# A change to a kernel

A Trainium2 kernel in Tile. Each change is traced through the code before it is run; then its result is given, and at the end why.

## The inputs

From the reference program:

~~~python
D_MODEL = 2048
BATCH = 1
SEQ = 512
DEPTH = 1
MIX_WIDTH = D_MODEL
HG_DK = 128
HG_DV = 128
HG_HEADS = (MIX_WIDTH // 2) // HG_DV
HG_K = HG_HEADS * HG_DK
HG_V = HG_HEADS * HG_DV
GDN_DK = 128
GDN_DV = 128
GDN_HEADS = (MIX_WIDTH - HG_V) // GDN_DV
GDN_K = GDN_HEADS * GDN_DK
GDN_V = GDN_HEADS * GDN_DV
CONV_W = 4
CHUNK = 64
D_FF = 4 * D_MODEL
N_DIR = 2
EPS = 1e-6
IN_SPLITS = (HG_K, HG_K, HG_K, HG_V, HG_V,
             GDN_K, GDN_K, GDN_V, GDN_V,
             N_DIR * GDN_HEADS, N_DIR * GDN_HEADS)
IN_COLS = sum(IN_SPLITS)
kernel_name = "hymba_style_hgrn2_gated_deltanet_encoder_layer"
_first_inputs = setup_inputs
_narrow_inputs = setup_inputs
~~~

The reference program's inputs, by name, type and shape:

~~~text
x: float32 [1, 512, 2048]
norm1_w: float32 [1, 2048]
w_in: float32 [1, 2048, 9248]
hg_lb_logits_fwd: float32 [2, 1024]
hg_lb_logits_bwd: float32 [2, 1024]
hg_norm_w: float32 [1, 128]
gdn_conv_w: float32 [1, 4, 3072]
gdn_a_log: float32 [1, 2, 8]
gdn_dt_bias: float32 [1, 2, 8]
gdn_norm_w: float32 [1, 128]
w_out: float32 [1, 2048, 2048]
norm2_w: float32 [1, 2048]
w_mlp_in: float32 [1, 2048, 8192]
w_mlp_out: float32 [1, 8192, 2048]
final_norm_w: float32 [2048]
~~~

## The kernel

This version passes the check below.

~~~python
from contextlib import ExitStack
import concourse.bass as bass
from concourse import mybir
from concourse._compat import with_exitstack
from concourse.masks import make_identity
F32 = mybir.dt.float32
F32R = mybir.dt.float32r
I32 = mybir.dt.int32
AF = mybir.ActivationFunctionType
ALU = mybir.AluOpType
AX = mybir.AxisListType
PSUM = bass.MemoryType.PSUM
DRAM = bass.MemoryType.DRAM
P = 128
T = 512
NT = T // P
D = 2048
KT = D // P
FF = 4 * D
HD = 128
NH = 8
EPS = 1e-6
BIG = 1e30
DK_SCALE = HD ** -0.5
HQ, HFF, HFB, HI, HG, GQ, GK, GV, GZ, GB = (i * 1024 for i in range(10))
@with_exitstack
def encoder_layer_kernel(ctx, tc, x, norm1_w, w_in, lb_fwd, lb_bwd, hg_norm_w, conv_w,
                         a_log, dt_bias, gdn_norm_w, w_out, norm2_w, w_mlp_in, w_mlp_out,
                         final_norm_w, out, dbg=None):
    nc = tc.nc
    act, dve, pool, pe, sp = nc.scalar, nc.vector, nc.gpsimd, nc.tensor, nc.sync
    x = x[0]
    w_in, w_out, w_mlp_in, w_mlp_out = w_in[0], w_out[0], w_mlp_in[0], w_mlp_out[0]
    out = out[0]
    def show(name, ap):
        if dbg and name in dbg:
            sp.dma_start(dbg[name], ap)
    def after(later, first):
        tc.add_manual_dep(getattr(later, "ins", later), getattr(first, "ins", first).name,
                          mybir.DependencyInfo(mybir.DependencyClass.NoSync, mybir.DependencyReason.DATA),
                          reason="issue order")
    const = ctx.enter_context(tc.tile_pool(name="const", bufs=1))
    big = ctx.enter_context(tc.tile_pool(name="big", bufs=1))
    wp = ctx.enter_context(tc.tile_pool(name="wp", bufs=1))
    small = ctx.enter_context(tc.tile_pool(name="small", bufs=2))
    psp = ctx.enter_context(tc.tile_pool(name="psp", bufs=2, space=PSUM))
    psm = ctx.enter_context(tc.tile_pool(name="psm", bufs=6, space=PSUM))
    dram = ctx.enter_context(tc.tile_pool(name="dram", bufs=1, space=DRAM))
    RAW_BUFS, HL_BUFS = 3, 3
    SUB_RATE = 800.0
    def bank(name):
        return psm.tile([P, 512], F32, tag="mx", name=name)
    def pbank(name):
        return psp.tile([P, 512], F32, tag="pj", name=name)
    def split(raw, name):
        wh = wp.tile([P, 1024], F32R, tag="wh", name="wh_" + name, bufs=HL_BUFS)
        wl = wp.tile([P, 1024], F32R, tag="wl", name="wl_" + name, bufs=HL_BUFS)
        act.activation(wh, raw, AF.Copy)
        dve.tensor_tensor(wl, raw, wh.bitcast(F32), ALU.subtract)
        return wh, wl
    def load_cols(w, k0, c0, name):
        with tc.high_priority():
            raw = wp.tile([P, 1024], F32, tag="raw", name="raw_" + name, bufs=RAW_BUFS)
            ld = sp.dma_start(raw.rearrange("p (k c) -> p k c", c=P),
                              w[k0 * P:(k0 + 8) * P, c0:c0 + P].rearrange("(k p) c -> p k c", p=P))
            if name.startswith("gk0"):
                after(ld, x_last)
            wh, wl = split(raw, name)
        return wh.rearrange("p (k c) -> p k c", c=P), wl.rearrange("p (k c) -> p k c", c=P)
    def load_rows(w, k0, c0, name):
        with tc.high_priority():
            raw = wp.tile([P, 1024], F32, tag="raw", name="raw_" + name, bufs=RAW_BUFS)
            sp.dma_start(raw.rearrange("p (k c) -> p k c", c=512),
                         w[k0 * P:(k0 + 2) * P, c0:c0 + 512].rearrange("(k p) c -> p k c", p=P))
            wh, wl = split(raw, name)
        return wh.rearrange("p (k c) -> p k c", c=512), wl.rearrange("p (k c) -> p k c", c=512)
    def mm3(ps, ah, al, bh, bl, start, stop):
        pe.matmul(ps, ah, bh, start=start, stop=False)
        pe.matmul(ps, ah, bl, start=False, stop=False)
        return pe.matmul(ps, al, bh, start=False, stop=stop)
    def project(w, c0, rh, rl, name, width=P, between=None):
        ps = pbank("pj_" + name)
        for half in range(2):
            if width == P:
                wh, wl = load_cols(w, half * 8, c0, f"{name}_{half}")
            else:
                with tc.high_priority():
                    raw = wp.tile([P, 1024], F32, tag="raw", name=f"raw_{name}_{half}", bufs=RAW_BUFS)
                    rv = raw.rearrange("p (k c) -> p k c", c=P)
                    pool.memset(rv, 0.0)
                    ld = sp.dma_start(rv[:, :, 0:width], w[half * 1024:(half + 1) * 1024,
                                                           c0:c0 + width].rearrange("(k p) c -> p k c", p=P))
                    after(ld, x_last)
                    wh, wl = split(raw, f"{name}_{half}")
                wh = wh.rearrange("p (k c) -> p k c", c=P)
                wl = wl.rearrange("p (k c) -> p k c", c=P)
            for quarter in range(2):
                for j in range(quarter * 4, quarter * 4 + 4):
                    k = half * 8 + j
                    if between is not None:
                        between(k)
                    mm3(ps, wh[:, j], wl[:, j], rh[:, k], rl[:, k], k == 0, k == KT - 1)
                yield ps
    x_in = [big.tile([P, 2, D], F32, tag=tg, name="x_" + tg) for tg in ("B00", "B10")]
    xs = [x_in[t // 2][:, t % 2] for t in range(NT)]
    with tc.high_priority():
        for t in range(NT):
            for i in range(2):
                x_last = sp.dma_start(xs[t][:, i * 1024:(i + 1) * 1024],
                                      x[t * P:(t + 1) * P, i * 1024:(i + 1) * 1024])
    ident = const.tile([P, P], F32, name="ident")
    make_identity(nc, ident)
    eps_c = const.tile([P, 1], F32, name="eps_c")
    dve.memset(eps_c, EPS)
    mhalf = const.tile([P, 1], F32, name="mhalf")
    dve.memset(mhalf, -0.5)
    phalf = const.tile([P, 1], F32, name="phalf")
    dve.memset(phalf, 0.5)
    vec = const.tile([P, 66], F32, name="vec")
    N1, N2, LBF, LBB, HGN, GDN = 0, 16, 32, 48, 64, 65
    ph1 = ExitStack()
    c1 = ph1.enter_context(tc.tile_pool(name="c1", bufs=1))
    wk = ph1.enter_context(tc.tile_pool(name="wk", bufs=1))
    WK_BUFS = 20
    def work(name):
        return wk.tile([P, 512], F32, tag="w", name=name, bufs=WK_BUFS)
    def v4(ap):
        return ap.rearrange("p (n t) -> p n t", t=P)
    convc = c1.tile([P, 96], F32, name="convc")
    lbc = c1.tile([P, 4, 8], F32, name="lbc")
    def small_vectors():
        rows = work("vrows")
        act.dma_start(rows[0:16, 0:P], norm1_w[0].rearrange("(k p) -> k p", p=P))
        act.dma_start(rows[16:32, 0:P], norm2_w[0].rearrange("(k p) -> k p", p=P))
        act.dma_start(rows[32:48, 0:P], lb_fwd.rearrange("r (k p) -> (r k) p", p=P))
        act.dma_start(rows[48:64, 0:P], lb_bwd.rearrange("r (k p) -> (r k) p", p=P))
        act.dma_start(rows[64:65, 0:P], hg_norm_w)
        act.dma_start(rows[65:66, 0:P], gdn_norm_w)
        act.dma_start(rows[0:96, P:2 * P], conv_w[0].rearrange("w (k p) -> (w k) p", p=P))
        pv = bank("pvec")
        pe.transpose(out=pv[:, 0:66], in_=rows[0:66, 0:P], identity=ident[0:66, 0:66])
        pe.transpose(out=pv[:, 128:224], in_=rows[0:96, P:2 * P], identity=ident[0:96, 0:96])
        dve.tensor_copy(vec, pv[:, 0:66])
        dve.tensor_copy(convc, pv[:, 128:224])
    def lower_bounds():
        mx = small.tile([P, 8], F32, name="lbmx")
        e0 = small.tile([P, 8], F32, name="lbe0")
        e1 = small.tile([P, 8], F32, name="lbe1")
        for d, base in ((0, LBF), (1, LBB)):
            l0, l1 = vec[:, base:base + 8], vec[:, base + 8:base + 16]
            dve.tensor_tensor(mx, l0, l1, ALU.max)
            dve.tensor_tensor(e0, l0, mx, ALU.subtract)
            dve.tensor_tensor(e1, l1, mx, ALU.subtract)
            act.activation(e0, e0, AF.Exp)
            act.activation(e1, e1, AF.Exp)
            dve.tensor_tensor(e1, e0, e1, ALU.add)
            dve.reciprocal(e1, e1)
            dve.tensor_tensor(lbc[:, 2 * d], e0, e1, ALU.mult)
            dve.tensor_scalar(lbc[:, 2 * d + 1], lbc[:, 2 * d], -1.0, 1.0, ALU.mult, ALU.add)
    hh = big.tile([P, KT, T], F32R, tag="A0", name="hh")
    hl = big.tile([P, KT, T], F32R, tag="A1", name="hl")
    def rms_scale(ss, n, width, name, post=None):
        r = small.tile([P, n], F32, name="rs_" + name, tag=f"rs{n}", bufs=4)
        dve.tensor_scalar(r, ss, 1.0 / width, EPS, ALU.mult, ALU.add)
        return r, pool.tensor_tensor(r, r, mhalf.to_broadcast([P, n]), ALU.pow)
    def row_norms():
        for t in range(NT):
            ss = small.tile([P, 4], F32, name=f"ss1_{t}", tag="ss1")
            for q in range(4):
                junk = work(f"sq_{t}_{q}")
                xq = xs[t][:, q * 512:(q + 1) * 512]
                if q % 2 == 0:
                    act.activation(junk, xq, AF.Square, accum_out=ss[:, q:q + 1])
                else:
                    dve.scalar_tensor_tensor(junk, xq, 1.0, xq, ALU.mult, ALU.mult, accum_out=ss[:, q:q + 1])
            s1 = small.tile([P, 1], F32, name=f"s1_{t}", tag="s1")
            dve.tensor_reduce(s1, ss, AX.X, ALU.add)
            r, last_pow = rms_scale(s1, 1, D, f"n1_{t}")
            dve.tensor_scalar(xs[t], xs[t], r, None, ALU.mult)
        return last_pow
    def h_transposes(ks):
        bs = [bank(f"tr1_{k}") for k in ks]
        for t in range(NT):
            for k, ps in zip(ks, bs):
                pe.transpose(out=ps[:, t * P:(t + 1) * P], in_=xs[t][:, k * P:(k + 1) * P], identity=ident)
        for k, ps in zip(ks, bs):
            act.activation(hh[:, k], ps, AF.Copy, scale=vec[:, N1 + k:N1 + k + 1])
            dve.scalar_tensor_tensor(hl[:, k], ps, vec[:, N1 + k:N1 + k + 1], hh[:, k].bitcast(F32),
                                     ALU.mult, ALU.subtract)
    ctx.enter_context(tc.manual_schedule(engines={mybir.EngineType.PE}))
    with tc.high_priority():
        small_vectors()
        x_pow = row_norms()
    tris = v4(work("tris"))
    up, lo, zero = tris[:, 0], tris[:, 1], tris[:, 2]
    upi = c1.tile([P, P], I32, name="upi")
    loi = c1.tile([P, P], I32, name="loi")
    neg_up = c1.tile([P, P], F32, name="neg_up")
    neg_lo = c1.tile([P, P], F32, name="neg_lo")
    pos_lo = c1.tile([P, P], F32, name="pos_lo")
    rst = c1.tile([P, T], F32, name="rst")
    def tri(dst, src, fill, lower, strict=False):
        s = -1 if lower else 1
        pool.affine_select(dst, src, pattern=[[s, P]], compare_op=ALU.is_gt if strict else ALU.is_ge,
                           fill=fill, base=0, channel_multiplier=-s)
    one = c1.tile([P, P], F32, name="one")
    def masks():
        pool.memset(one, 1.0)
        pool.memset(zero, 0.0)
        tri(up, one, 0.0, False)
        tri(lo, one, 0.0, True)
        dve.tensor_copy(upi, up)
        dve.tensor_copy(loi, lo)
        tri(neg_up, zero, -BIG, False)
        tri(neg_lo, zero, -BIG, True)
        tri(pos_lo, zero, BIG, True)
        pool.memset(rst, 1.0)
        pool.memset(rst[:, 0:T:32], 0.0)
    masks()
    CF64, CF128, WBF, SFX, CB64, CB128, WAB, PFX, TOTF, TOTB = range(10)
    beta = c1.tile([P, NT, 16], F32, name="beta")
    cum = c1.tile([P, 10, NT, 8], F32, name="cum")
    gdec = c1.tile([P, 6, NT, 8], F32, name="gdec")
    EGF, EGB, KSF, KSB, DLF, DLB = range(6)
    gc_rows = dram.tile([16, T], F32, name="gc_rows")
    def decays():
        yield "ba"
        pba = banks_of.pop("ba")
        ba = work("ba")
        act.activation(ba[0:32, :], pba[0:32, :], AF.Copy)
        yield 1
        pn = bank("pban")
        for n in range(NT):
            pe.transpose(out=pn[:, n * 32:(n + 1) * 32], in_=ba[0:32, n * P:(n + 1) * P],
                         identity=ident[0:32, 0:32])
        nat = pn[:, 0:128].rearrange("p (n c) -> p n c", c=32)
        act.activation(beta, nat[:, :, 0:16], AF.Sigmoid)
        dtb = small.tile([P, 16], F32, name="dtb")
        nal = small.tile([P, 16], F32, name="nal")
        sp.dma_start(dtb, dt_bias.rearrange("o d h -> o (d h)").to_broadcast([P, 16]))
        sp.dma_start(nal, a_log.rearrange("o d h -> o (d h)").to_broadcast([P, 16]))
        ebase = small.tile([P, 1], F32, name="ebase")
        dve.memset(ebase, 2.718281828459045)
        after(pool.tensor_tensor(nal, ebase.to_broadcast([P, 16]), nal, ALU.pow), x_pow)
        tw = work("sp")
        t5 = tw[:, 0:5 * 64].rearrange("p (i n c) -> p i n c", i=5, c=16)
        xa, e, s, s2, acc = (t5[:, i] for i in range(5))
        b16 = dtb.unsqueeze(1).to_broadcast([P, NT, 16])
        dve.tensor_tensor(xa, nat[:, :, 16:32], b16, ALU.add)
        dve.tensor_scalar(e, xa, -1.0, None, ALU.mult)
        dve.tensor_tensor(e, e, xa, ALU.min)
        act.activation(e, e, AF.Exp)
        dve.tensor_scalar(s, e, 2.0, None, ALU.add)
        dve.reciprocal(s, s)
        dve.tensor_tensor(s, e, s, ALU.mult)
        dve.tensor_tensor(s2, s, s, ALU.mult)
        dve.tensor_scalar(acc, s2, 1.0 / 17, None, ALU.mult)
        for c in (15, 13, 11, 9, 7, 5, 3):
            dve.scalar_tensor_tensor(acc, acc, 1.0 / c, s2, ALU.add, ALU.mult)
        dve.scalar_tensor_tensor(acc, acc, 1.0, s, ALU.add, ALU.mult)
        dve.tensor_scalar(xa, xa, 0.0, None, ALU.max)
        dve.scalar_tensor_tensor(acc, acc, 2.0, xa, ALU.mult, ALU.add)
        dve.tensor_scalar(nal, nal, -1.0, None, ALU.mult)
        g = c1.tile([P, NT, 16], F32, name="g")
        dve.tensor_tensor(g, acc, nal.unsqueeze(1).to_broadcast([P, NT, 16]), ALU.mult)
        show("beta", beta.rearrange("p n c -> p (n c)"))
        show("g", g.rearrange("p n c -> p (n c)"))
        yield 4
        cw = [work("cm0"), work("cm1")]
        cm = [v4(cw[0])[:, i] for i in range(4)] + [v4(cw[1])[:, i] for i in range(4)]
        upb, lob, wbf, wab, ups, los = cm[:6]
        pool.tensor_copy(upb, up)
        pool.memset(upb[0:64, 64:128], 0.0)
        pool.tensor_copy(lob, lo)
        pool.memset(lob[64:128, 0:64], 0.0)
        tri(los, one, 0.0, True, strict=True)
        tri(ups, one, 0.0, False, strict=True)
        pool.tensor_copy(wbf, upb)
        pool.tensor_scalar(wbf[0:64, 0:64], los[0:64, 0:64], -1.0, None, ALU.mult)
        pool.tensor_copy(wab, lob)
        pool.tensor_scalar(wab[64:128, 64:128], ups[64:128, 64:128], -1.0, None, ALU.mult)
        pc = bank("pcum")
        for i, (m, d) in enumerate(((upb, 0), (up, 0), (wbf, 0), (los, 0), (lob, 1), (lo, 1), (wab, 1),
                                    (ups, 1), (one, 0), (one, 1))):
            pe.matmul(pc[:, i * 32:(i + 1) * 32], m, g[:, :, d * 8:(d + 1) * 8], start=True, stop=True)
        dve.tensor_copy(cum, pc[:, 0:320].rearrange("p (i n h) -> p i n h", i=10, h=8))
        for i, j in ((EGF, CF128), (EGB, CB128), (KSF, SFX), (KSB, PFX), (DLF, TOTF), (DLB, TOTB)):
            act.activation(gdec[:, i], cum[:, j], AF.Exp)
        for d, m in ((0, upb), (1, lob)):
            pr = bank(f"prow{d}")
            for n in range(NT):
                pe.matmul(pr[0:8, n * P:(n + 1) * P], g[:, n, d * 8:(d + 1) * 8], m, start=True, stop=True)
            rw = work(f"rowsb{d}")
            act.activation(rw[0:8, :], pr[0:8, :], AF.Copy)
            sp.dma_start(gc_rows[d * 8:(d + 1) * 8, :], rw[0:8, :])
        show("cum", cum.rearrange("p i n h -> p (i n h)"))
        yield 0
    def conv_silu(ps, ch, name):
        y = work("cv_" + name)
        w = [convc[:, 24 * j + ch:24 * j + ch + 1] for j in range(4)]
        act.activation(y, ps, AF.Copy, scale=w[2])
        dve.scalar_tensor_tensor(y[:, 2:T], ps[:, 0:T - 2], w[0], y[:, 2:T], ALU.mult, ALU.add)
        dve.scalar_tensor_tensor(y[:, 1:T], ps[:, 0:T - 1], w[1], y[:, 1:T], ALU.mult, ALU.add)
        dve.scalar_tensor_tensor(y[:, 0:T - 1], ps[:, 1:T], w[3], y[:, 0:T - 1], ALU.mult, ALU.add)
        act.activation(y, y, AF.Silu)
        return y
    k_sp = dram.tile([NH, P, T], F32, name="k_sp")
    m_sp = dram.tile([P, 64, 64], F32, name="m_sp")
    c_sp = dram.tile([2, NH, NT, 64, 64], F32, name="c_sp")
    x_sp = dram.tile([P, 64, 64], F32, name="x_sp")
    xt_sp = dram.tile([P, 64, 64], F32, name="xt_sp")
    ccol = c1.tile([P, 2, NT, 8], F32, name="ccol")
    ssk = c1.tile([P, NT, 8], F32, name="ssk")
    def bcast_rows(d, h, name):
        gb = work(name)
        sp.dma_start(gb, gc_rows[d * 8 + h:d * 8 + h + 1, :].to_broadcast([P, T]))
        return gb
    def decay_matrix(gb, wa, wb, mask, sign, h):
        for n in range(NT):
            for half, w in ((0, wa), (1, wb)):
                c = n * P + half * 64
                dve.scalar_tensor_tensor(gb[:, c:c + 64], gb[:, c:c + 64], cum[:, w, n, h:h + 1],
                                         mask[:, half * 64:half * 64 + 64], ALU.subtract, ALU.add)
        act.activation(gb, gb, AF.Exp, scale=sign)
    def delta_first(h):
        yield f"gk{h}"
        k = conv_silu(banks_of.pop(f"gk{h}"), NH + h, f"k{h}")
        sp.dma_start(k_sp[h], k)
        yield 2
        yield ("decays",)
        gbs = [bcast_rows(d, h, f"gb1_{d}_{h}") for d in range(2)]
        decay_matrix(gbs[0], CF128, CF64, pos_lo, -1.0, h)
        decay_matrix(gbs[1], WAB, CB64, neg_lo, 1.0, h)
        yield 2
        G = bank(f"G{h}")
        for n in range(NT):
            c = slice(n * P, (n + 1) * P)
            pe.matmul(G[:, c], k[:, c], k[:, c], start=True, stop=True)
        junk = work(f"junk{h}")
        for n in range(NT):
            c = slice(n * P, (n + 1) * P)
            dve.scalar_tensor_tensor(junk[:, c], G[:, c], 1.0, ident, ALU.mult, ALU.mult,
                                     accum_out=ssk[:, n, h:h + 1])
        rk2 = small.tile([P, NT], F32, name=f"rk2_{h}", tag="rk2")
        dve.tensor_scalar(rk2, ssk[:, :, h], EPS, None, ALU.add)
        dve.reciprocal(rk2, rk2)
        nck = small.tile([P, 2, NT], F32, name=f"nck_{h}", tag="nck")
        for d in range(2):
            dve.tensor_tensor(ccol[:, d, :, h], beta[:, :, d * 8 + h], rk2, ALU.mult)
            dve.tensor_scalar(nck[:, d], ccol[:, d, :, h], -1.0, None, ALU.mult)
        for d in range(2):
            gb = gbs[d]
            for n in range(NT):
                c = slice(n * P, (n + 1) * P)
                dve.scalar_tensor_tensor(gb[:, c], G[:, c], nck[:, d, n:n + 1], gb[:, c], ALU.mult, ALU.mult)
            p0 = d * 64 + h * 8
            g4 = v4(gb)
            for a in range(2):
                r = slice(a * 64, a * 64 + 64)
                sp.dma_start(m_sp[p0 + a:p0 + 8:2].rearrange("n r c -> r n c"), g4[r, :, r])
            sp.dma_start(c_sp[d, h].rearrange("n r c -> r n c"), g4[64:128, :, 0:64])
        yield 0
    def substitution():
        Y = big.tile([P, 64, 64], F32, tag="B10", name="Y")
        prod = wk.tile([P, 1024], F32, name="prod")
        with tc.high_priority():
            sp.dma_start(Y[0:64], m_sp[0:64])
            sp.dma_start(Y[64:128], m_sp[64:128])
        for j in range(1, 63):
            n = 63 - j
            pv = prod[:, 0:n * j].rearrange("p (i c) -> p i c", c=j)
            dve.tensor_tensor(pv, Y[:, j:j + 1, 0:j].to_broadcast([P, n, j]),
                              Y[:, j + 1:64, j:j + 1].to_broadcast([P, n, j]), ALU.mult)
            dve.tensor_tensor(Y[:, j + 1:64, 0:j], Y[:, j + 1:64, 0:j], pv, ALU.add)
            yield 2 * (n * j + 70)
        pool.memset(Y.rearrange("p r c -> p (r c)")[:, 0:4096:65], 1.0)
        sp.dma_start(x_sp, Y)
        for q in range(8):
            xt = work(f"xt{q}")
            xv = xt.rearrange("p (c r) -> p c r", r=64)
            act.activation(xv, Y[:, :, q * 8:(q + 1) * 8].rearrange("p r c -> p c r"), AF.Copy)
            sp.dma_start(xt_sp[:, q * 8:(q + 1) * 8, :], xv)
        yield 0
    mixh = big.tile([P, NH, T], F32, tag="B00", name="mixh")
    def head_norm(o, qcol, wcol, dst, name):
        o4 = v4(o)
        ss = small.tile([P, NT], F32, name="oss_" + name, tag="oss")
        on = work("on_" + name)
        for n in range(NT):
            act.activation(v4(on)[:, n], o4[:, n], AF.Square, accum_out=ss[:, n:n + 1])
        r = small.tile([P, NT], F32, name="orr_" + name, tag="orr")
        if qcol is None:
            dve.tensor_scalar(r, ss, DK_SCALE * DK_SCALE / HD, EPS, ALU.mult, ALU.add)
            pool.tensor_tensor(r, r, mhalf.to_broadcast([P, NT]), ALU.pow)
            dve.tensor_scalar(r, r, DK_SCALE, None, ALU.mult)
        else:
            dve.tensor_tensor(r, qcol, qcol, ALU.mult)
            dve.tensor_tensor(r, r, ss, ALU.mult)
            dve.tensor_scalar(r, r, 1.0 / HD, EPS, ALU.mult, ALU.add)
            pool.tensor_tensor(r, r, mhalf.to_broadcast([P, NT]), ALU.pow)
            dve.tensor_tensor(r, r, qcol, ALU.mult)
        dve.tensor_tensor(v4(on), o4, r.unsqueeze(2).to_broadcast([P, NT, P]), ALU.mult)
        yield 3
        act.activation(dst, transpose4(on, "on_" + name), AF.Copy, scale=wcol)
    def transpose4(src, name):
        pt = bank("tr_" + name)
        for n in range(NT):
            pe.transpose(out=pt[:, n * P:(n + 1) * P], in_=src[:, n * P:(n + 1) * P], identity=ident)
        return pt
    amf = c1.tile([P, NT, P], F32, name="amf")
    amb = c1.tile([P, NT, P], F32, name="amb")
    pool.memset(amf, 0.0)
    pool.memset(amb, 0.0)
    def b32(ap):
        return ap.rearrange("p (b j) -> p b j", j=32)
    def pairs(ap, j):
        return ap.rearrange("p (m two j) -> p m two j", two=2, j=j)
    class Direction:
        pass
    def hgrn_gates(h, d, pf, q):
        lbv, oml = lbc[:, 2 * d, h:h + 1], lbc[:, 2 * d + 1, h:h + 1]
        s1, s2 = work(f"s1_{d}_{h}"), work(f"s2_{d}_{h}")
        act.activation(s1, pf, AF.Sigmoid)
        act.activation(s2, pf, AF.Sigmoid, scale=-1.0)
        act.activation(s1, s1, AF.Ln, scale=oml, bias=lbv)
        c, cr, cl = work(f"c_{d}_{h}"), work(f"cr_{d}_{h}"), work(f"cl_{d}_{h}")
        if d == 0:
            dve.tensor_tensor_scan(c, rst, s1, 0.0, ALU.mult, ALU.add)
        else:
            dve.tensor_tensor_scan(c[:, ::-1], rst, s1[:, ::-1], 0.0, ALU.mult, ALU.add)
        ref = 15 if d == 0 else 16
        last = 31 if d == 0 else 0
        c32 = b32(c)
        dve.tensor_tensor(b32(cr), c32, c32[:, :, ref:ref + 1].to_broadcast([P, 16, 32]), ALU.subtract)
        dve.tensor_tensor(b32(cl), c32, c32[:, :, last:last + 1].to_broadcast([P, 16, 32]), ALU.subtract)
        r = Direction()
        r.d = d
        r.first, r.second = (0, 1) if d == 0 else (1, 0)
        r.dl32 = small.tile([P, 16], F32, name=f"dl32_{d}_{h}", tag="dl32", bufs=4)
        act.activation(s1, cr, AF.Exp)
        act.activation(cr, cr, AF.Exp, scale=-1.0)
        act.activation(cl, cl, AF.Exp, scale=-1.0)
        act.activation(r.dl32, c32[:, :, last], AF.Exp)
        act.activation(c, c, AF.Exp)
        dve.tensor_tensor(s1, q, s1, ALU.mult)
        dve.scalar_tensor_tensor(cr, s2, oml, cr, ALU.mult, ALU.mult)
        dve.tensor_tensor(c, q, c, ALU.mult)
        dve.scalar_tensor_tensor(cl, s2, oml, cl, ALU.mult, ALU.mult)
        r.qp, r.kp, r.qi, r.ks = s1, cr, c, cl
        return r
    def hgrn_extend(h, r, size, dl, name):
        n = T // (2 * size)
        dl2 = dl.rearrange("p (m two) -> p m two", two=2)
        qv, kv = pairs(r.qi, size), pairs(r.ks, size)
        dve.tensor_tensor(qv[:, :, r.second], qv[:, :, r.second],
                          dl2[:, :, r.first:r.first + 1].to_broadcast([P, n, size]), ALU.mult)
        dve.tensor_tensor(kv[:, :, r.first], kv[:, :, r.first],
                          dl2[:, :, r.second:r.second + 1].to_broadcast([P, n, size]), ALU.mult)
        out_dl = small.tile([P, n], F32, name=f"{name}_{r.d}_{h}", tag=name, bufs=4)
        dve.tensor_tensor(out_dl, dl2[:, :, 0], dl2[:, :, 1], ALU.mult)
        return out_dl
    def hgrn_scores_32(h, r):
        r.A = bank(f"A_{r.d}_{h}")
        for n in range(NT):
            b = n * P
            pe.matmul(r.A[:, b:b + P], r.kp[:, b:b + P], r.qp[:, b:b + P], start=True, stop=True)
            for a in range(2):
                s0, t0 = 64 * a + 32 * r.first, 64 * a + 32 * r.second
                pe.matmul(r.A[s0:s0 + 32, b + t0:b + t0 + 32], r.ks[:, b + s0:b + s0 + 32],
                          r.qi[:, b + t0:b + t0 + 32], start=True, stop=True)
        r.dl64 = hgrn_extend(h, r, 32, r.dl32, "dl64")
    def hgrn_scores_64(h, r):
        s0, t0 = 64 * r.first, 64 * r.second
        for n in range(NT):
            b = n * P
            pe.matmul(r.A[s0:s0 + 64, b + t0:b + t0 + 64], r.ks[:, b + s0:b + s0 + 64],
                      r.qi[:, b + t0:b + t0 + 64], start=True, stop=True)
        dve.copy_predicated((amf, amb)[r.d], (upi, loi)[r.d].unsqueeze(1).to_broadcast([P, NT, P]), v4(r.A))
        r.dl128 = hgrn_extend(h, r, 64, r.dl64, "dl128")
    def hgrn_states(h, r, v):
        KV = bank(f"KV_{r.d}_{h}")
        order = (0, 1, 2) if r.d == 0 else (3, 2, 1)
        for n in order:
            c = slice(n * P, (n + 1) * P)
            pe.matmul(KV[:, c], r.kn[:, c], v[:, c], start=True, stop=True)
        r.S = work(f"S_{r.d}_{h}")
        prev = None
        for n in order:
            c = slice(n * P, (n + 1) * P)
            if prev is None:
                act.activation(r.S[:, c], KV[:, c], AF.Copy)
            else:
                dve.scalar_tensor_tensor(r.S[:, c], r.S[:, prev], r.dl128[:, n:n + 1], KV[:, c], ALU.mult, ALU.add)
            prev = c
    def hgrn_keys(h, r):
        kps = transpose4(r.ks, f"ks_{r.d}_{h}")
        r.kn = work(f"kn_{r.d}_{h}")
        act.activation(r.kn, kps, AF.Copy)
    def hgrn_head(h):
        yield f"hq{h}"
        pq = banks_of.pop(f"hq{h}")
        q = work(f"hq{h}")
        act.activation(q, pq, AF.Sigmoid)
        dve.tensor_tensor(q, q, pq, ALU.mult)
        yield f"hff{h}"
        f = hgrn_gates(h, 0, banks_of.pop(f"hff{h}"), q)
        yield f"hfb{h}"
        b = hgrn_gates(h, 1, banks_of.pop(f"hfb{h}"), q)
        yield 1
        hgrn_scores_32(h, f)
        yield 1
        hgrn_scores_64(h, f)
        yield f"hi{h}"
        vT = work(f"vT{h}")
        act.activation(vT, banks_of.pop(f"hi{h}"), AF.Copy)
        hgrn_keys(h, f)
        hgrn_scores_32(h, b)
        yield 1
        v = work(f"vn{h}")
        act.activation(v, transpose4(vT, f"v{h}"), AF.Copy)
        hgrn_scores_64(h, b)
        yield 1
        hgrn_states(h, f, v)
        yield 1
        hgrn_keys(h, b)
        at = work(f"at{h}")
        dve.tensor_tensor(v4(at), amf, amb, ALU.add)
        yield 1
        hgrn_states(h, b, v)
        yield 1
        o = bank(f"o{h}")
        for n in range(NT):
            c = slice(n * P, (n + 1) * P)
            pe.matmul(o[:, c], at[:, c], v[:, c], start=(n == 0), stop=False, skip_group_check=True)
            if n > 0:
                pe.matmul(o[:, c], f.qi[:, c], f.S[:, (n - 1) * P:n * P], start=False, stop=(n == 3),
                          skip_group_check=True)
        yield 1
        for n in range(NT - 1):
            c = slice(n * P, (n + 1) * P)
            pe.matmul(o[:, c], b.qi[:, c], b.S[:, (n + 1) * P:(n + 2) * P], start=False, stop=True,
                      skip_group_check=True)
        yield from head_norm(o, None, vec[:, HGN:HGN + 1], mixh[:, h], f"hg{h}")
        yield 0
    def delta_second(h):
        k = work(f"kr{h}")
        sp.dma_start(k, k_sp[h])
        tf = wk.tile([P, NT, P], F32, name=f"tf{h}", tag="tf", bufs=2)
        tb = wk.tile([P, NT, P], F32, name=f"tb{h}", tag="tb", bufs=2)
        pool.memset(tf[64:128, :, 0:64], 0.0)
        pool.memset(tb[0:64, :, 64:128], 0.0)
        ex = wk.tile([P, NT, 64], F32, name=f"ex{h}", tag="ex", bufs=1)
        cc = wk.tile([P, 2, NT, 64], F32, name=f"cc{h}", tag="cc", bufs=1)
        pf0, pb0 = h * 8, 64 + h * 8
        blk = lambda d_, p_: d_[p_:p_ + 8 - (p_ % 8):2].rearrange("n r c -> r n c")
        sp.dma_start(tf[0:64, :, 0:64], blk(xt_sp, pf0))
        sp.dma_start(tf[64:128, :, 64:128], blk(xt_sp, pf0 + 1))
        sp.dma_start(tb[0:64, :, 0:64], blk(x_sp, pb0))
        sp.dma_start(tb[64:128, :, 64:128], blk(x_sp, pb0 + 1))
        sp.dma_start(ex[0:64], blk(x_sp, pf0))
        sp.dma_start(ex[64:128], blk(xt_sp, pb0 + 1))
        for d in range(2):
            sp.dma_start(cc[64:128, d], c_sp[d, h].rearrange("n r c -> r n c"))
        df, db = bcast_rows(0, h, f"gb2_0_{h}"), bcast_rows(1, h, f"gb2_1_{h}")
        yield f"gq{h}"
        q = conv_silu(banks_of.pop(f"gq{h}"), h, f"q{h}")
        b, a = slice(64, 128), slice(0, 64)
        ym = bank(f"ym{h}")
        for n in range(NT):
            pe.matmul(ym[a, n * 64:n * 64 + 64], cc[b, 0, n], tf[b, n, b], start=True, stop=True)
            pe.matmul(ym[a, 256 + n * 64:256 + n * 64 + 64], cc[b, 1, n], ex[b, n], start=True, stop=True)
        ys = work(f"ys{h}")
        act.activation(ys[a, :], ym[a, :], AF.Copy)
        decay_matrix(df, CF64, WBF, neg_up, 1.0, h)
        decay_matrix(db, WAB, CB64, neg_lo, 1.0, h)
        yield 2
        kps = transpose4(k, f"gk{h}")
        ksf, ksb = work(f"ksf{h}"), work(f"ksb{h}")
        col4 = lambda ap: ap.unsqueeze(2).to_broadcast([P, NT, P])
        dve.tensor_tensor(v4(ksf), v4(kps), col4(gdec[:, KSF, :, h]), ALU.mult)
        dve.tensor_tensor(v4(ksb), v4(kps), col4(gdec[:, KSB, :, h]), ALU.mult)
        cols = small.tile([P, 6, NT], F32, name=f"cols{h}", tag="cols")
        rk, irk, af, cef, ceb, rq = (cols[:, i] for i in range(6))
        dve.tensor_scalar(rk, ssk[:, :, h], EPS, None, ALU.add)
        pool.tensor_tensor(irk, rk, phalf.to_broadcast([P, NT]), ALU.pow)
        pool.tensor_tensor(rk, rk, mhalf.to_broadcast([P, NT]), ALU.pow)
        dve.tensor_tensor(af, beta[:, :, h], rk, ALU.mult)
        dve.scalar_tensor_tensor(cef, ccol[:, 0, :, h], -1.0, gdec[:, EGF, :, h], ALU.mult, ALU.mult)
        dve.tensor_scalar(ceb, gdec[:, EGB, :, h], -1.0, None, ALU.mult)
        cb = ccol[:, 1, :, h]
        yield 1
        zm = bank(f"zm{h}")
        for n in range(NT):
            pe.matmul(zm[a, n * 64:n * 64 + 64], ex[a, n], ys[a, n * 64:n * 64 + 64], start=True, stop=True)
            pe.matmul(zm[b, n * 64:n * 64 + 64], ys[a, 256 + n * 64:256 + n * 64 + 64], tb[a, n, a],
                      start=True, stop=True)
        act.activation(tf[a, :, b], zm[a, 0:256].rearrange("p (n c) -> p n c", c=64), AF.Copy)
        act.activation(tb[b, :, a], zm[b, 0:256].rearrange("p (n c) -> p n c", c=64), AF.Copy)
        yield f"gv{h}"
        vT = conv_silu(banks_of.pop(f"gv{h}"), 2 * NH + h, f"v{h}")
        Pt = bank(f"Pt{h}")
        for n in range(NT):
            c = slice(n * P, (n + 1) * P)
            pe.matmul(Pt[:, c], k[:, c], q[:, c], start=True, stop=True)
        dve.tensor_tensor(df, df, Pt, ALU.mult)
        dve.tensor_tensor(db, db, Pt, ALU.mult)
        q2 = work(f"q2{h}")
        act.activation(q2, q, AF.Square)
        yield 2
        pss = bank(f"pss{h}")
        for n in range(NT):
            pe.matmul(pss[:, n:n + 1], q2[:, n * P:(n + 1) * P], one[:, 0:1], start=True, stop=True)
        dve.tensor_scalar(rq, pss[:, 0:NT], EPS, None, ALU.add)
        pool.tensor_tensor(rq, rq, mhalf.to_broadcast([P, NT]), ALU.pow)
        dve.tensor_scalar(rq, rq, DK_SCALE, None, ALU.mult)
        vps = transpose4(vT, f"gv{h}")
        rvf, rvb = work(f"rvf{h}"), work(f"rvb{h}")
        dve.tensor_tensor(v4(rvf), v4(vps), col4(af), ALU.mult)
        dve.tensor_tensor(v4(rvb), v4(vps), col4(irk), ALU.mult)
        yield 2
        o = bank(f"go{h}")
        stb = [bank(f"st{d}_{h}") for d in range(2)]
        oi = [work(f"oi{d}_{h}") for d in range(2)]
        S = [None, None]
        for i in range(NT):
            R, V, cs = [None, None], [None, None], [None, None]
            for d in range(2):
                n = i if d == 0 else NT - 1 - i
                c = cs[d] = slice(n * P, (n + 1) * P)
                st, rv = stb[d], (rvf, rvb)[d]
                if i == 0:
                    R[d] = rv[:, c]
                    continue
                pe.matmul(st[:, 0:128], k[:, c], S[d], start=True, stop=True)
                pe.matmul(st[:, 128:256], q[:, c], S[d], start=True, stop=True)
                R[d] = wk.tile([P, P], F32, name=f"R{d}_{i}_{h}", tag="R", bufs=3)
                dve.scalar_tensor_tensor(R[d], st[:, 0:128], (cef, ceb)[d][:, n:n + 1], rv[:, c],
                                         ALU.mult, ALU.add)
                act.activation(oi[d][:, c], st[:, 128:256], AF.Copy,
                               scale=gdec[:, (EGF, EGB)[d], n, h:h + 1])
            if i > 0:
                yield 1
            for d in range(2):
                n = i if d == 0 else NT - 1 - i
                pe.matmul(stb[d][:, 256:384], (tf, tb)[d][:, n], R[d], start=True, stop=True)
                V[d] = wk.tile([P, P], F32, name=f"V{d}_{i}_{h}", tag="V", bufs=3)
                act.activation(V[d], stb[d][:, 256:384], AF.Copy, scale=1.0 if d == 0 else cb[:, n:n + 1])
            yield 1
            if i < NT - 1:
                for d in range(2):
                    n = i if d == 0 else NT - 1 - i
                    st = stb[d]
                    pe.matmul(st[:, 384:512], (ksf, ksb)[d][:, cs[d]], V[d], start=True, stop=True)
                    Sn = wk.tile([P, P], F32, name=f"S{d}_{i}_{h}", tag="S", bufs=5)
                    if i == 0:
                        dve.tensor_copy(Sn, st[:, 384:512])
                    else:
                        dve.scalar_tensor_tensor(Sn, S[d], gdec[:, (DLF, DLB)[d], n, h:h + 1], st[:, 384:512],
                                                 ALU.mult, ALU.add)
                    S[d] = Sn
            for d in range(2):
                pe.matmul(o[:, cs[d]], (df, db)[d][:, cs[d]], V[d], start=(i == 0 and d == 0), stop=True,
                          skip_group_check=True)
            if i < NT - 1:
                yield 1
        osb = work(f"osb{h}")
        dve.tensor_tensor(osb[:, 128:512], o[:, 128:512], oi[0][:, 128:512], ALU.add)
        act.activation(osb[:, 0:128], o[:, 0:128], AF.Copy)
        dve.tensor_tensor(osb[:, 0:384], osb[:, 0:384], oi[1][:, 0:384], ALU.add)
        yield from head_norm(osb, rq, vec[:, GDN:GDN + 1], mix["g"][:, h], f"gd{h}")
        yield 0
    def gate(name, dst):
        yield name
        pz = banks_of.pop(name)
        s = work("gt_" + name)
        act.activation(s, pz, AF.Silu)
        yield ("head", name)
        dve.tensor_tensor(dst(), dst(), s, ALU.mult)
        yield 0
    banks_of, done, mix = {}, set(), {}
    running = []
    class Job:
        def __init__(self, gen, name):
            self.gen, self.name, self.wait, self.need = gen, name, 0, None
        def step(self):
            if self.need is not None:
                if self.need not in done:
                    return True
                self.need = None
            elif self.wait > 0:
                self.wait -= 1
                if self.wait > 0:
                    return True
            y = next(self.gen, None)
            if y is None or y == 0:
                done.add(("end", self.name))
                return False
            if isinstance(y, int):
                self.wait = y
            else:
                self.need = y if isinstance(y, str) else ("end", GATED[y[1]] if len(y) == 2 else y[0])
                if self.need in done:
                    return self.step()
            return True
    def advance():
        for job in list(running):
            if not job.step():
                running.remove(job)
    def start(gen, name):
        job = Job(gen, name)
        running.append(job)
        if not job.step():
            running.remove(job)
    def column_tile(name, c0, width=P, between=None):
        for i, ps in enumerate(project(w_in, c0, hh, hl, name, width, between)):
            if i == 3:
                banks_of[name] = ps
                done.add(name)
            if steps_after is not None:
                steps_after()
            advance()
    GATED = {}
    for h in range(NH):
        GATED[f"gg{h}"] = f"hgrn{h}"
        GATED[f"gz{h}"] = f"delta{h}"
    steps_after = None
    start(decays(), "decays")
    with tc.high_priority():
        h_transposes(range(0, 6))
    column_tile("ba", GB, 32, lambda k: h_transposes([k + 5]) if 0 < k < 11 else None)
    lower_bounds()
    show("hh", hh.bitcast(F32).rearrange("p k t -> p (k t)"))
    for h in range(NH):
        start(delta_first(h), f"first{h}")
        column_tile(f"gk{h}", GK + h * P)
    sub = substitution()
    budget = [0.0]
    def substitute():
        budget[0] += SUB_RATE
        while budget[0] > 0:
            c = next(sub, None)
            if c is None:
                return
            budget[0] -= c
    for h in range(NH):
        start(hgrn_head(h), f"hgrn{h}")
        for nm, c0 in (("hq", HQ), ("hff", HFF), ("hfb", HFB), ("hi", HI)):
            column_tile(f"{nm}{h}", c0 + h * P)
            if h == 0 and nm == "hq":
                steps_after = substitute
    for _ in sub:
        pass
    steps_after = None
    mix["g"] = big.tile([P, NH, T], F32, tag="B10", name="mixg")
    gates = [(f"gg{h}", HG + h * P, lambda h=h: mixh[:, h]) for h in range(NH)]
    gates += [(f"gz{h}", GZ + h * P, lambda h=h: mix["g"][:, h]) for h in range(NH)]
    LATE = 5
    def one_gate():
        nm, c0, dst = gates.pop(0)
        start(gate(nm, dst), nm)
        column_tile(nm, c0)
    early = len(gates) - LATE
    for h in range(NH):
        start(delta_second(h), f"delta{h}")
        column_tile(f"gq{h}", GQ + h * P)
        column_tile(f"gv{h}", GV + h * P)
        while early > 0 and len(gates) - LATE > early * (NH - 1 - h) // NH:
            one_gate()
    while gates:
        one_gate()
    while running:
        advance()
    show("oh", mixh.rearrange("p k t -> p (k t)"))
    show("og", mix["g"].rearrange("p k t -> p (k t)"))
    mh = big.tile([P, KT, T], F32R, tag="A0", name="mh")
    ml = big.tile([P, KT, T], F32R, tag="A1", name="ml")
    for k in range(KT):
        src = mixh[:, k] if k < NH else mix["g"][:, k - NH]
        act.activation(mh[:, k], src, AF.Copy)
        dve.tensor_tensor(ml[:, k], src, mh[:, k].bitcast(F32), ALU.subtract)
    ph1.close()
    ph2 = ctx.enter_context(tc.tile_pool(name="ph2", bufs=1))
    h2h = ph2.tile([P, KT, T], F32R, name="h2h")
    h2l = ph2.tile([P, KT, T], F32R, name="h2l")
    x2 = [big.tile([P, 2, D], F32, tag=tg, name="x2_" + tg) for tg in ("B00", "B10")]
    def x2v(t, g):
        return x2[t // 2][:, t % 2, g * 512:(g + 1) * 512]
    ss2 = const.tile([P, NT, 4], F32, name="ss2")
    ss3 = const.tile([P, NT, 4], F32, name="ss3")
    r2 = const.tile([P, NT], F32, name="r2")
    def h2_tile(k):
        g, j = k // 4, k % 4
        pt = (pbank if k < 12 else bank)(f"tr2_{k}")
        for t in range(NT):
            pe.transpose(out=pt[:, t * P:(t + 1) * P], in_=x2v(t, g)[:, j * P:(j + 1) * P], identity=ident)
        act.activation(h2h[:, k], pt, AF.Copy, scale=vec[:, N2 + k:N2 + k + 1])
        dve.scalar_tensor_tensor(h2l[:, k], pt, vec[:, N2 + k:N2 + k + 1], h2h[:, k].bitcast(F32),
                                 ALU.mult, ALU.subtract)
    for t in range(NT):
        for i in range(2):
            sp.dma_start(x2[t // 2][:, t % 2, i * 1024:(i + 1) * 1024],
                         x[t * P:(t + 1) * P, i * 1024:(i + 1) * 1024])
    for g in range(4):
        banks = [bank(f"wo_{g}_{t}") for t in range(NT)]
        for kk in range(KT // 2):
            wh, wl = load_rows(w_out, kk * 2, g * 512, f"wo{g}_{kk}")
            for j in range(2):
                k = kk * 2 + j
                for t in range(NT):
                    mm3(banks[t], mh[:, k, t * P:(t + 1) * P], ml[:, k, t * P:(t + 1) * P], wh[:, j], wl[:, j],
                        k == 0, k == KT - 1)
            if g > 0 and kk % 2 == 1:
                h2_tile((g - 1) * 4 + kk // 2)
        for t in range(NT):
            dve.tensor_tensor(x2v(t, g), x2v(t, g), banks[t], ALU.add)
            jk = ph2.tile([P, 512], F32, tag="xr", name=f"jk_{g}_{t}", bufs=2)
            act.activation(jk, x2v(t, g), AF.Square, accum_out=ss2[:, t, g:g + 1])
    for t in range(NT):
        show(f"x2_{t}", x2[t // 2][:, t % 2])
    dve.tensor_reduce(r2, ss2, AX.X, ALU.add)
    dve.tensor_scalar(r2, r2, 1.0 / D, EPS, ALU.mult, ALU.add)
    dve.reciprocal(r2, r2)
    FB = 8
    NB = FF // (FB * P)
    def hidden(hid, f, pa, name):
        rl = ph2.tile([P, T], F32, tag="rl", name="rl" + name, bufs=2)
        act.activation(rl, pa, AF.Relu)
        dve.tensor_tensor(rl, rl, rl, ALU.mult)
        act.activation(hid[:, 0, f], rl, AF.Copy)
        dve.tensor_tensor(hid[:, 1, f], rl, hid[:, 0, f].bitcast(F32), ALU.subtract)
    def finish(fb, g, t, ps):
        dve.scalar_tensor_tensor(x2v(t, g), ps, r2[:, t:t + 1], x2v(t, g), ALU.mult, ALU.add)
        if fb == NB - 1:
            jk = ph2.tile([P, 512], F32, tag="xr", name=f"jk3_{g}_{t}", bufs=2)
            act.activation(jk, x2v(t, g), AF.Square, accum_out=ss3[:, t, g:g + 1])
    def last_norm(t):
        s3 = small.tile([P, 1], F32, name=f"s3_{t}", tag="s3")
        dve.tensor_reduce(s3, ss3[:, t], AX.X, ALU.add)
        r, _ = rms_scale(s3, 1, D, f"n3_{t}")
        for i in range(2):
            xv = x2[t // 2][:, t % 2, i * 1024:(i + 1) * 1024]
            dve.scalar_tensor_tensor(xv, xv, r, fw[i], ALU.mult, ALU.mult)
            sp.dma_start(out[t * P:(t + 1) * P, i * 1024:(i + 1) * 1024], xv)
    def hid_mm(ps, hid, f, t, wh, wl):
        c = slice(t * P, (t + 1) * P)
        mm3(ps, hid[:, 0, f, c], hid[:, 1, f, c], wh, wl, f == 0, f == FB - 1)
    for fb in range(NB):
        hid = big.tile([P, 2, FB, T], F32R, tag=f"A{fb % 2}", name=f"hid{fb}")
        tiles = [project(w_mlp_in, (fb * FB + f) * P, h2h, h2l, f"mi{fb}_{f}") for f in range(FB)]
        if fb == 0:
            for _ in range(3):
                next(tiles[0])
            h2_tile(12)
            next(tiles[1])
            for k in (13, 14, 15):
                h2_tile(k)
            next(tiles[1])
        for f in range(FB):
            for pa in tiles[f]:
                pass
            hidden(hid, f, pa, f"{fb}_{f}")
        for g in range(4):
            if fb == NB - 1 and g == 3:
                break
            banks = [bank(f"mo{fb}_{g}_{t}") for t in range(NT)]
            for kk in range(FB // 2):
                wh, wl = load_rows(w_mlp_out, fb * FB + kk * 2, g * 512, f"mo{fb}_{g}_{kk}")
                for j in range(2):
                    for t in range(NT):
                        hid_mm(banks[t], hid, kk * 2 + j, t, wh[:, j], wl[:, j])
            for t in range(NT):
                finish(fb, g, t, banks[t])
    wlast = big.tile([P, 2, FB, 512], F32R, tag=f"A{NB % 2}", name="wlast")
    for kk in range(FB // 2):
        k0 = (NB - 1) * FB + kk * 2
        raw = wp.tile([P, 1024], F32, tag="raw", name=f"raw_last{kk}", bufs=RAW_BUFS)
        sp.dma_start(raw.rearrange("p (k c) -> p k c", c=512),
                     w_mlp_out[k0 * P:(k0 + 2) * P, 1536:2048].rearrange("(k p) c -> p k c", p=P))
        dst = wlast[:, :, kk * 2:kk * 2 + 2].rearrange("p s k c -> p s (k c)")
        act.activation(dst[:, 0], raw, AF.Copy)
        dve.tensor_tensor(dst[:, 1], raw, dst[:, 0].bitcast(F32), ALU.subtract)
    fw = [wp.tile([P, 1024], F32, tag="raw", name=f"fw{i}", bufs=RAW_BUFS) for i in range(2)]
    for i in range(2):
        sp.dma_start(fw[i], final_norm_w[i * 1024:(i + 1) * 1024].unsqueeze(0).to_broadcast([P, 1024]))
    for t in range(NT):
        ps = bank(f"last{t}")
        for f in range(FB):
            hid_mm(ps, hid, f, t, wlast[:, 0, f], wlast[:, 1, f])
        finish(NB - 1, 3, t, ps)
        last_norm(t)
_INS = ['x', 'norm1_w', 'w_in', 'hg_lb_logits_fwd', 'hg_lb_logits_bwd', 'hg_norm_w', 'gdn_conv_w',
        'gdn_a_log', 'gdn_dt_bias', 'gdn_norm_w', 'w_out', 'norm2_w', 'w_mlp_in', 'w_mlp_out', 'final_norm_w']
_OUTS = [((1, 512, 2048), 'float32')]
def kernel(**inputs):
    import numpy as _np
    import concourse.bacc as _bacc
    import concourse.tile as _tile
    from concourse import mybir as _mybir
    from concourse.bass_utils import run_bass_kernel_spmd as _run
    nc = _bacc.Bacc("TRN2", target_bir_lowering=False, num_devices=1)
    arrays, args = {}, []
    for name in _INS:
        a = _np.ascontiguousarray(inputs[name])
        arrays[f"in_{name}_dram"] = a
        args.append(nc.dram_tensor(f"in_{name}_dram", a.shape, _mybir.dt.from_np(a.dtype), kind="ExternalInput").ap())
    for i, (shape, dtype) in enumerate(_OUTS):
        dt = _mybir.dt.from_np(_np.dtype(dtype))
        args.append(nc.dram_tensor(f"out_{i}_dram", shape, dt, kind="ExternalOutput").ap())
    with _tile.TileContext(nc) as tc:
        encoder_layer_kernel(tc, *args)
    r = _run(nc, [arrays], core_ids=[0])
    got = tuple(r.results[0][f"out_{i}_dram"] for i in range(len(_OUTS)))
    return got[0]
~~~

## The check

Each version is built for the chip and then run in the instruction-level simulator with its race detector on. The run must end, and the outputs must be finite and agree with the reference within bounds. A version can fail by a data race, a semaphore race, a deadlock, NaN or inf, wrong values, a read of memory that it has not written, or a refusal by the build. The simulator fills memory that was never written with NaN and refuses most reads of bytes that still belong to an earlier tile. Tile gives a tile its slot at its first write; tiles of one tag take their slots in the order in which the code first writes them, while other ready work may be reordered; a deadlock over slots is found when the kernel is built.

## Change 1, to the kernel above

~~~diff
--- before.py
+++ after.py
@@ -331,7 +331,7 @@
         gbs = [bcast_rows(d, h, f"gb1_{d}_{h}") for d in range(2)]
         decay_matrix(gbs[0], CF128, CF64, pos_lo, -1.0, h)
         decay_matrix(gbs[1], WAB, CB64, neg_lo, 1.0, h)
-        yield 2
+        yield 3
         G = bank(f"G{h}")
         for n in range(NT):
             c = slice(n * P, (n + 1) * P)
@@ -513,9 +513,9 @@
         yield f"hi{h}"
         vT = work(f"vT{h}")
         act.activation(vT, banks_of.pop(f"hi{h}"), AF.Copy)
-        hgrn_keys(h, f)
         hgrn_scores_32(h, b)
         yield 1
+        hgrn_keys(h, f)
         v = work(f"vn{h}")
         act.activation(v, transpose4(vT, f"v{h}"), AF.Copy)
         hgrn_scores_64(h, b)
@@ -736,18 +736,19 @@
     sub = substitution()
     budget = [0.0]
     def substitute():
+        if any(("end", f"first{h}") not in done for h in range(NH)):
+            return
         budget[0] += SUB_RATE
         while budget[0] > 0:
             c = next(sub, None)
             if c is None:
                 return
             budget[0] -= c
+    steps_after = substitute
     for h in range(NH):
         start(hgrn_head(h), f"hgrn{h}")
         for nm, c0 in (("hq", HQ), ("hff", HFF), ("hfb", HFB), ("hi", HI)):
             column_tile(f"{nm}{h}", c0 + h * P)
-            if h == 0 and nm == "hq":
-                steps_after = substitute
     for _ in sub:
         pass
     steps_after = None
~~~

### Trace

1. The hunks in order.
 - `delta_first`: `yield 2` becomes `yield 3` between the `decay_matrix` calls and `G`. It stretches the lives of `k` and `gbs` (tag "w", 20 slots) and shifts bank `G` (tag "mx", 6 banks) and the writes to `m_sp`, `c_sp`, `ssk`, `ccol`.
 - `hgrn_head`: `hgrn_keys(h, f)` moves behind `hgrn_scores_32(h, b)` and a `yield 1`. It shifts bank `tr_ks_0_h`, work tile `kn` and the reads of `f.ks`.
 - Driver: `substitute` returns until every `("end", "first{h}")` is in `done`, and `steps_after` is set before the loop instead of after `hq0`.

2. Clock: count `advance()` calls, with `ba` done at 0 and four per column. `decays` pops at 0, resumes at 1, waits 4, ends at 5. `gk0` is done at 4: `k` is written there. After `yield 2`, step 6 finds `("end","decays")` in `done`, recurses, and loads `gbs`. With wait 3, `G` comes at 9 instead of 8. Head h: `k` at 4(h+1), `gbs` two later, `G` and the spills five later. `gc_rows` and `cum` are written at 5, before the read at 6.

3. Do longer lives overfill tag "w"? At step 9, `k0`, two `gbs` and `junk0` live beside `k1` (written at 8) and `tris`: about six of 20. Head 1's `gbs` arrive at 10, after head 0 is finished. In the middle, head 4: `k4` at 20, `G4` at 25, `k5` at 24, the same picture. `rk2` and `nck` are born and consumed inside one step, so two buffers suffice.

4. Last trip: `gk7` done at 32, `G7` and its `m_sp` writes at 37. Column `hq0` covers 33-36 and `hff0` starts at 37. Under the old rule `substitute` would be called first at 37, before that step's `advance()`, and would read `m_sp` ahead of head 7's write. Does the guard catch it? `Job.step` runs `done.add(("end", self.name))` on `y == 0`; the job is named `f"first{h}"`, matching the guard. At 37 `("end","first7")` is missing, so it returns. At 38 all eight are present and `sp.dma_start(Y[0:64], m_sp[0:64])` is traced after every write. Tile derives the RAW dependency, so high priority cannot lift the load over them.

5. Does the recurrence still end? Cost is the sum over j=1..62 of 2((63-j)j+70) = 83328+8680 = 92008. At 800 a call, resumption past j=62 needs call 116 (115 calls give 92000). Calls start at 38, so the tail runs at 153, before 160. `for _ in sub` would drain any remainder anyway. `x_sp` and `xt_sp` are therefore traced before `delta_second(0)` starts, and `mixg` takes B10 after the last use of `Y`.

6. The tail's `xt` tiles now fall at 153, after `hgrn_gates(7, 0)` at 152. Live then: `q7`, four tiles of `f`, and `on` of head 6, whose transpose comes at 153's `advance()`. Six, and each `xt` needs only its copy and DMA before release. No slot waits on later code.

7. Moved keys: is `f.ks` still intact and final? Its last modification is `hgrn_extend(h, r, 64, ...)` inside `hgrn_scores_64(h, f)`, before `yield f"hi{h}"`. `hgrn_scores_32(h, b)` alters only `b.qi` and `b.ks`. `kn` is written in the step after `hi`, and `hgrn_states(h, f, v)` reads it one step later. The name exists before its read.

8. Banks in that step: `A_b` is open, then `tr_ks`, then `tr_v`: three of six. `A_b` is consumed by `copy_predicated` at the end of `hgrn_scores_64(h, b)`. Accumulation is untouched: each transpose writes its own whole bank, and `A_b` keeps its start=True overwrites in order on PE. Tile serializes cross-engine bank use.

9. Work slots for head 7 at 161: `f.qi`, `f.ks`, four of `b`, `vT`, `kn`, `v` make nine, plus `k`, `df`, `db` of `delta_second(0)`: twelve of 20. PE's manual order keeps the written order, in which the `ks` and `v` transposes come after their producers, so they close no circular wait with them. From `hgrn_states(f)` on, timing is unchanged.

10. Scope check: the guard's `h` is local to the generator expression; `done` exists earlier; `column_tile` reads `steps_after` from the enclosing function. No new operand form appears.

11. The riskiest access is the load of `Y` from `m_sp` after `G7` slipped to 37; `if any(("end", f"first{h}") not in done ...)` closes it. Nothing else found breaks, so a pass is forecast.

Verdict before the run: it passes the check (chance of passing: 95 in 100).

### Result

The version passed the check.

## Why change 1 passed

A near version produced NaN or inf:

~~~text
NonfiniteError: m_sp_212 has 32768 nan elements, 12.5%
~~~

From that version to this one:

~~~diff
--- before.py
+++ after.py
@@ -737,4 +737,6 @@
     budget = [0.0]
     def substitute():
+        if any(("end", f"first{h}") not in done for h in range(NH)):
+            return
         budget[0] += SUB_RATE
         while budget[0] > 0:
@@ -743,10 +745,9 @@
                 return
             budget[0] -= c
+    steps_after = substitute
     for h in range(NH):
         start(hgrn_head(h), f"hgrn{h}")
         for nm, c0 in (("hq", HQ), ("hff", HFF), ("hfb", HFB), ("hi", HI)):
             column_tile(f"{nm}{h}", c0 + h * P)
-            if h == 0 and nm == "hq":
-                steps_after = substitute
     for _ in sub:
         pass
~~~

The place most easily broken is the load of `Y` from `m_sp`. Counting `advance()` calls from the end of column `ba`, `gk7` completes at 32, head 7 loads its `gbs` at 34, and `yield 3` puts `G7` and its `m_sp` writes at 37. In the near version `steps_after` was armed only after `hq0`, whose calls are 33 to 36. `column_tile` calls `steps_after()` before `advance()`, so at 37 the load was traced ahead of head 7's writes, and no read-after-write edge could arise.

The message fits: head 7 owns eight 64x64 blocks in each direction, 32768 elements, which is 12.5% of one 64-partition load. That it is the load into `Y[0:64]` or `Y[64:128]` is likely; the message does not name it.

Here `if any(("end", f"first{h}") not in done for h in range(NH)): return` refuses the calls at 33 to 37, and the load is traced at 38, after all eight heads. Arming earlier is then harmless. The original kernel's `yield 2` put `G7` at 36, one call before the load. The rule, from the code and from Tile's tracking by access history, is that a read depends only on writes traced before it.

On a chip. No chip run of this version is shown, and a pass in the simulator leaves that open.

The trace in hindsight. The forecast was right. Step 4 decided it: writes at 37, the load refused at 37 and made at 38, and the result under the old arming foretold, which the near run's NaN in `m_sp` confirms. No step that the forecast needs is false, but two slot counts run high. Step 3 counts `tris` as live at 9, though its last reads are traced in `decays` at 5, which leaves five tiles. Step 9 counts four tiles of `b` at 161, though `b.qp` and `b.kp` are last read by `hgrn_scores_32(h, b)` at 160, which leaves ten. The recount gives the same 92008 total cost, tail at call 116 and so at 153, and six live work tiles there. The pass settles the doubts over slots in tag "w" and over the moved `hgrn_keys(h, f)` for the build and the simulator. No step rested on left-out lines.

To carry over. When a generator's delay changes in a kernel whose trace order comes from a step counter, count the step at which the last producer writes a DRAM tile and the step at which its consumer is first called, including which of the two runs first inside a step.
